# A change to a kernel

A Trainium2 kernel in raw Bass. Each change is traced through the code before it is run; then its result is given, and at the end why.

## The inputs

From the reference program:

~~~python
D_MODEL = 2048
BATCH = 1
SEQ = 256
DEPTH = 1
N_HEADS = 16
QK_NOPE_DIM = 128
QK_ROPE_DIM = 64
QK_HEAD_DIM = QK_NOPE_DIM + QK_ROPE_DIM
V_HEAD_DIM = 128
Q_LORA_RANK = 512
KV_LORA_RANK = 512
ROPE_THETA = 10000.0
Q_BLOCK = 128
POOL_WINDOWS = (2, 4, 8, 16)
POOL_GROUPS = 4
POOL_GROUP_DIM = D_MODEL // 8
POOL_WIDTH = POOL_GROUPS * POOL_GROUP_DIM
N_BRANCHES = 2
D_FF = (8 * D_MODEL + 3 * 256 - 1) // (3 * 256) * 256
EPS = 1e-6
IN_SPLITS = (Q_LORA_RANK, KV_LORA_RANK, QK_ROPE_DIM, POOL_WIDTH, N_BRANCHES * D_MODEL)
D_IN = sum(IN_SPLITS)
CHUNK = 64
SB_HEADS = 8
SB_HEAD_DIM = 128
SB_WIDTH = SB_HEADS * SB_HEAD_DIM
SGU_GROUPS = 8
SGU_GROUP_DIM = 128
SGU_WIDTH = SGU_GROUPS * SGU_GROUP_DIM
SGU_LEN = 128
D_FF_2 = 4 * D_MODEL
IN_COLS = 3 * SB_WIDTH + 2 * SGU_WIDTH + 2 * D_MODEL
_drawn_inputs = setup_inputs
def setup_inputs(seed=0):
    out = dict(first_inputs(seed))
    for name, value in second_inputs(seed + 1).items():
        if name != "x":
            out[name + "_2"] = value
    return out
def setup_inputs(seed=0):
    import zlib
    import numpy as np
    out = dict(_drawn_inputs(seed))
    spreads = {}
    factors = {'attn_norm_g': 4.413,
     'b_gate': 8.0,
     'q_a_norm_g': 8.0,
     'kv_a_norm_g': 8.0,
     'q_norm_g': 8.0,
     'k_norm_g': 8.0,
     'pool_scale': 14.532,
     'ffn_norm_g': 12.816,
     'g_q_2': 200.0,
     'g_k_2': 200.0,
     'sgu_ln_g_2': 38.384,
     'sgu_ln_b_2': 200.0,
     'b_spatial_2': 31.616,
     'g_mix_2': 5.24,
     'g_ff_2': 8.0}
    for name, (base, spread) in spreads.items():
        noise = np.random.default_rng([zlib.crc32(name.encode()), seed]).standard_normal(out[name].shape)
        drawn = base * np.exp(spread * noise) if base else spread * noise
        out[name] = __import__('jax').numpy.asarray(drawn.astype(out[name].dtype))
    for name, factor in factors.items():
        out[name] = (out[name] * factor).astype(out[name].dtype)
    return out
~~~

## The kernel

This version passes the check below. Parts that the changes do not touch are left out, as marked.

~~~python
import numpy as np
import concourse.bass as bass
from concourse import mybir
F32 = mybir.dt.float32
F32R = mybir.dt.float32r
I32 = mybir.dt.int32
ALU = mybir.AluOpType
ACT = mybir.ActivationFunctionType
AX = mybir.AxisListType
P = 128
TOK = 2
S = TOK * P
D = 2048
KC = D // P
N = 512
EPS = 1e-6
Q_RANK, KV_RANK, ROPE, POOL = 512, 512, 64, 1024
NOPE, VDIM, HEADS = 128, 128, 16
QK = NOPE + ROPE
# ... lines 20 to 26 left out
PAIRS = HEADS // 2
# ... lines 28 to 55 left out
FULL = (KC, N)
SHORT = (4, N)
SUB = [FULL, (4, 2 * QK), SHORT]
# ... lines 59 to 67 stand in the diff
    ("ffn", NB1 - 2, [FULL, FULL] + [SHORT] * 4),
    ("ffn_last", 1, [FULL, FULL] + [SHORT] * 8),
# ... lines 70 to 78 left out
class At:
    def __init__(self, name, i=0):
        gran = panel = 0
        for stage, turns, panels in PLAN:
            sizes = [k // 2 for k, _ in panels]
            if stage == name:
                break
            gran += turns * sum(sizes)
            panel += turns * len(panels)
        self.i, self.panels = i, panels
        self.gran0, self.panel0 = gran, panel
        self.starts = [sum(sizes[:p]) for p in range(len(sizes) + 1)]
        self.per = self.starts[-1]
        assert turns == 1 or self.per % (2 * RAW) == 0
    def gran(self, p, k=0):
        return self.i * self.per + (self.gran0 + self.starts[p] + k)
    def slot(self, p, k=0):
        return (self.gran0 + self.starts[p] + k) % SPLIT
    def raw_slot(self, p, k=0):
        return (self.gran0 + self.starts[p] + k) // 2 % RAW
    def loads(self, p, k=0):
        return self.i * (16 * self.per // (2 * RAW)) + 16 * ((self.gran0 + self.starts[p] + k) // (2 * RAW) + 1)
    def end(self, p):
        return self.gran(p, self.panels[p][0] // 2)
    def panel(self, p):
        return self.i * len(self.panels) + (self.panel0 + p)
    def pair(self, p):
        return (self.panel0 + p) % 2
def two_blocks(nc, x, positions, attn_norm_g, w_in, b_gate, q_a_norm_g, w_q_b, kv_a_norm_g, w_kv_b,
# ... lines 108 to 118 left out
    xres = place("xres", [P, TOK, D])
# ... lines 120 to 127 left out
    act_t = place("act_t", [P, KC, S])
# ... lines 129 to 146 left out
    def part(start, *shape):
        size = int(np.prod(shape))
        ap = arena[:, start:start + size]
        if len(shape) == 2:
            return ap.rearrange("p (a b) -> p a b", a=shape[0])
        if len(shape) == 3:
            return ap.rearrange("p (a b c) -> p a b c", a=shape[0], b=shape[1])
        return ap
# ... lines 155 to 157 left out
    gain_ckv = part(4096, N)
    junk = part(4608, N)
# ... lines 160 to 166 stand in the diff
    q_rope = part(2560, S)
    last_q_rope = part(3072, S)
    qk_x = xres[:, 0, 0:1536].rearrange("p (f n i) -> p f n i", f=4, n=12)
    qk_m = xres[:, 1, 0:1536].rearrange("p (a n i) -> p a n i", a=4, n=12)
# ... lines 171 to 173 left out
    probs = part(4096, 2, 384)
    squares = xres[:, 0, 0:TOK * 2 * QK].rearrange("p (t h d) -> p t h d", t=TOK, h=2)
# ... lines 176 to 231 left out
    pairs = [nc.alloc_psum_tensor(f"pair{i}", [P, TOK, N], F32) for i in range(2)]
    aux = nc.alloc_psum_tensor("aux", [P, 4, N], F32)
    third = aux[:, 2:4, :]
    tail_bank = [pairs[1][:, 0, :], pairs[1][:, 1, :], aux[:, 0, :]]
    sem = nc.alloc_semaphore
# ... lines 237 to 276 left out
    qk_done = sem("qk_done")
    qk_turned = sem("qk_turned")
# ... lines 279 to 284 stand in the diff
    scored = sem("scored")
    max_ready = sem("max_ready")
    exp_done = sem("exp_done")
    p_ready = sem("p_ready")
    p_turned = sem("p_turned")
    p_copied = sem("p_copied")
    av_done = sem("av_done")
    av_stored = sem("av_stored")
# ... lines 293 to 298 left out
    moving = sem("moving")
# ... lines 300 to 324 left out
    def token_rows(ap):
        return ap.rearrange("(t p) n -> p t n", p=P)
    block = nc.Block()
    with block:
        @block.sync
        def _(sp):
            def load(at, p, w, col, row0=0, groups=None):
                kch, n = at.panels[p]
                for g in range(kch // 4) if groups is None else groups:
                    k = 2 * g
                    sp.wait_ge(lo_ready, at.gran(p, k) + 2)
                    rows = w[bass.ds(row0 + g * 4 * P, 4 * P), bass.ds(col, n)]
                    sp.dma_start(raw[:, at.raw_slot(p, k), :, 0:n],
                                 rows.rearrange("(c p) n -> p c n", p=P)
                                 ).then_inc(raw_loaded[at.raw_slot(p, k)], 16)
            def move_half(n):
                sp.wait_ge(row_flipped, n + 1)
                r, f, kq = BLOCKS[n - 2]
                sp.wait_ge(lhs_ready, 8 * f + 2 * kq + 2)
                for f in range(2, 4):
                    for a in range(4):
                        sp.dma_start(turn_t[n % 2][f * 32:(f + 1) * 32, a],
# ... lines 347 to 349 left out
            for b in range(4):
                blk = slice(b * N, (b + 1) * N)
                if b == 0:
                    sp.dma_start(xres[:, 0, blk], x[0, 0:P, blk]).then_inc(x_first, 16)
                    sp.dma_start(xres[:, 1, blk], x[0, P:S, blk]).then_inc(x_loaded[0], 16)
                else:
                    sp.dma_start(xres[:, :, blk], token_rows(x[0])[:, :, blk]).then_inc(x_loaded[b], 16)
                if b < 2:
                    rows = w1[b * 4 * P:(b + 1) * 4 * P, COL_POOL:COL_POOL + N].rearrange("(c p) n -> p c n", p=P)
                    sp.dma_start(raw[:, b, 0:2, :], rows[:, 0:2]).then_inc(raw_first[b], 16)
                    sp.dma_start(raw[:, b, 2:4, :], rows[:, 2:4]).then_inc(raw_loaded[b], 16)
                else:
                    load(at, 0, w1, COL_POOL, groups=[b])
            for p, col in enumerate((COL_POOL + N, COL_KR, 0, COL_KV)):
                load(at, p + 1, w1, col)
# ... lines 365 to 372 stand in the diff
                sp.wait_ge(qk_flipped, u)
                for f in range(2, 4):
# ... lines 375 to 395 stand in the diff
            load(at, 1, w_out[0], N, groups=[0])
            move_half(3)
            load(at, 1, w_out[0], N, groups=[1, 2, 3])
            for p in range(2, 4):
                load(at, p, w_out[0], p * N)
            at = At("ffn_first")
            load(at, 0, w_ffn_gate[0], 0)
            load(at, 1, w_ffn_up[0], 0, groups=[0])
            move_half(7)
            load(at, 1, w_ffn_up[0], 0, groups=[1, 2, 3])
            def ffn_block(at, i):
                load(at, 0, w_ffn_gate[0], i * N + N)
                load(at, 1, w_ffn_up[0], i * N + N)
                for j in range(4):
                    load(at, 2 + j, w_ffn_down[0], j * N, i * N)
            with sp.Fori(0, NB1 - 2) as i:
                ffn_block(At("ffn", i), i)
            ffn_block(At("ffn_last"), NB1 - 2)
            for j in range(4):
                load(At("ffn_last"), 6 + j, w_ffn_down[0], j * N, (NB1 - 1) * N)
            starts = (0, SB, COL_VS, COL_U, 2 * SB)
            at = At("in2")
            load(at, 0, w2, 0, groups=[0])
# ... lines 419 to 452 left out
            last = At("ffn2_last")
            for j in range(3):
                sp.wait_ge(evac_done, last.panel(5 + j) + 1 + EVAC_CREDIT)
                sp.dma_start(token_rows(out[0])[:, :, j * N:(j + 1) * N],
                             xres[:, :, j * N:(j + 1) * N]).then_inc(out_done, 16)
            for n, (t, c0, c1) in enumerate(TAIL):
                sp.wait_ge(tail_rows, n + 1)
                sp.dma_start(out[0, t * P:(t + 1) * P, c0:c1], xres[:, t, c0:c1]).then_inc(out_done, 16)
            sp.wait_ge(out_done, (3 + len(TAIL)) * 16)
        @block.gpsimd
        def _(pool):
            def to_all(dst, row, what):
                pool.dma_start(dst, row.partition_broadcast(P)).then_inc(loaded[what], 16)
# ... lines 466 to 488 left out
            with pool.Fori(1, PAIRS) as u:
                pool.wait_ge(bias_used, u)
                to_all(bias, b_gate[0, bass.ds(u * N, N)], "bias")
                pool.wait_ge(qk_flipped, u)
                pool.sem_inc(moving, 1)
                for f in range(2):
# ... lines 495 to 500 stand in the diff
                    pool.wait_ge(moved_taken, b)
                pool.sem_inc(moving, 1)
                for f in range(4):
                    for a in range(4):
                        pool.dma_start(dst[f * 32:(f + 1) * 32, a], src[a * 32:(a + 1) * 32, f]
# ... lines 506 to 543 left out
        def _(act):
            def hi(at, p, k0, k1, after_panel=None):
                for k in range(k0, k1):
                    width = at.panels[p][1] if after_panel is None else after_panel
                    act.wait_ge(raw_loaded[at.raw_slot(p, k)], at.loads(p, k))
                    act.wait_ge(gran_used, at.gran(p, k) + 1)
                    h = (at.gran0 + at.starts[p] + k) % 2
                    nc.scalar.activation(w_hi[:, at.slot(p, k), :, 0:width],
                                         raw[:, at.raw_slot(p, k), 2 * h:2 * h + 2, 0:width],
                                         ACT.Copy).then_inc(hi_ready, 1)
            def panel_done(at, p):
                act.wait_ge(gran_used, at.end(p) + SPLIT)
            def root(n_before, dst, src):
                act.wait_ge(ms_ready, n_before + 1)
                nc.scalar.activation(dst, src, ACT.Sqrt).then_inc(rms_ready, 1)
            def squares_of(b, at=None, p=None):
# ... lines 560 to 565 left out
                if b == 3:
                    act.sem_inc(sumsq, 1)
# ... lines 568 to 572 left out
            def first_half(b):
                act.wait_ge(raw_first[b], 16)
                act.wait_ge(gran_used, at.gran(0, 2 * b) + 1)
                nc.scalar.activation(w_hi[:, at.slot(0, 2 * b), :, :], raw[:, b, 0:2, :],
                                     ACT.Copy).then_inc(hi_ready, 1)
            def scaled_pieces(kq):
                for p in (2 * kq, 2 * kq + 1):
                    t = p % 2
                    act.wait_ge(scaled, p + 1)
                    nc.scalar.activation(lhs_hi[:, 4 * kq:4 * kq + 4, t * P:(t + 1) * P],
                                         mix[:, t, kq * N:(kq + 1) * N].rearrange("p (c t) -> p c t", c=4),
                                         ACT.Copy).then_inc(lhs_hi_ready, 1)
            def moved_block(n, kq, free):
# ... lines 586 to 589 left out
                nc.scalar.activation(hid_rows(lhs_hi, 4 * kq), turn_t[n % 2].rearrange("p a n i -> p n a i"),
                                     ACT.Copy).then_inc(lhs_hi_ready, 2)
            def refill(kq):
                nc.scalar.activation(lhs_hi[:, 4 * kq:4 * kq + 4, :], act_t[:, 4 * kq:4 * kq + 4, :],
                                     ACT.Copy).then_inc(lhs_hi_ready, 1)
            def bridge(r, at, p, nxt, between=None):
# ... lines 596 to 601 left out
                if between is not None:
                    between()
                hi(nxt, 0, 4, 7)
                moved_block(n + 3, 3, at.gran(p, 8) + SPLIT)
# ... lines 606 to 613 stand in the diff
            hi(at, 0, 3, 5)
            scaled_pieces(2)
# ... lines 616 to 631 left out
            def low_squares(p):
# ... lines 633 to 637 left out
                act.sem_inc(sumsq, 1)
            for p in range(2, 5):
                hi(at, p, 0, 4)
                if p == 4:
# ... lines 642 to 646 left out
                    act.sem_inc(kr_sq, 1)
# ... lines 648 to 673 left out
            def moved_low():
                act.wait_ge(low_moved, 512)
                for b in range(2):
                    nc.scalar.activation(hid_rows(low_hi, 4 * b), low_t[b].rearrange("p a n i -> p n a i"),
                                         ACT.Copy).then_inc(low_hi_ready, 2)
            def attend_a(u):
                root(u + 2, inv, inv)
            def attend_b(u):
                act.wait_ge(qk_moved_pool, u * 128)
                act.wait_ge(qk_moved_sp, u * 128)
                def moved_rows(n0, n1):
                    return qk_m[:, :, n0:n1, :].rearrange("p a n i -> p n a i")
                nc.scalar.activation(q_tn.rearrange("p h (t a i) -> p (h t) a i", t=TOK, a=4), moved_rows(0, 4),
                                     ACT.Copy)
                nc.scalar.activation(q_rope.rearrange("p (t a i) -> p t a i", t=TOK, a=4), moved_rows(8, 10),
                                     ACT.Copy)
                for h in range(2):
                    own = slice(h * ROPE, (h + 1) * ROPE)
                    nc.scalar.activation(k_rope[own, h, :].rearrange("p (t a i) -> p t a i", t=TOK, a=4),
                                         qk_m[own, :, 10:12, :].rearrange("p a n i -> p n a i"), ACT.Copy)
                act.drain().then_inc(qk_copied, 1)
            def last_b():
                act.wait_ge(qk_turned, 1)
                nc.scalar.activation(q_tn, aux[:, 0, :].rearrange("p (h t) -> p h t", h=2), ACT.Copy)
                nc.scalar.activation(k_tn, aux[:, 1, :].rearrange("p (h t) -> p h t", h=2), ACT.Copy)
                nc.scalar.activation(last_q_rope, aux[:, 2, 0:S], ACT.Copy)
                for h in range(2):
                    own = slice(h * ROPE, (h + 1) * ROPE)
                    nc.scalar.activation(k_rope[own, h, :], aux[own, 3, 0:S], ACT.Copy)
                act.drain().then_inc(qk_copied, 1)
            def attend_c(u):
                act.wait_ge(max_ready, u)
                for h in range(2):
                    for t in range(TOK):
                        c = slice(0, P) if t == 0 else slice(P, 3 * P)
                        nc.scalar.activation(probs[:, h, c], probs[:, h, c], ACT.Exp,
# ... lines 710 to 739 stand in the diff
                if has_last:
                    attend_b(u)
                hi(at, p + 2, 0, 2)
                if last:
                    panel_done(at, p)
                    refill(0)
                act.wait_ge(gate_in, u + 1)
                nc.scalar.activation(gate_tmp, gate_tmp, ACT.Sigmoid).then_inc(gate_out, 1)
                if has_last:
                    attend_c(u)
# ... lines 750 to 780 stand in the diff
            refill(3)
            hi(at, 0, 14, 24)
# ... lines 783 to 792 left out
            def hid_turn(b, c0=0, first=0):
                act.wait_ge(moved, (b + first) * 256 + 256)
                nc.scalar.activation(hid_rows(low_hi, c0), turn_out.rearrange("p a n i -> p n a i"),
                                     ACT.Copy).then_inc(hid_hi_ready, 1)
# ... lines 797 to 802 left out
            act.sem_inc(hid_ready, 1)
# ... lines 804 to 853 left out
            def qk_moved(b):
                act.wait_ge(moved, 256 * (T_QK + b + 1))
                nc.scalar.activation(hid_rows(qk_t, 4 * b), turn_out.rearrange("p a n i -> p n a i"),
                                     ACT.Copy).then_inc(moved_taken, 1)
# ... lines 858 to 860 left out
            for p in range(1, 10):
# ... lines 862 to 875 left out
                elif p <= 8:
                    dst = vs if p <= 6 else us
# ... lines 878 to 881 left out
                    if p == 6:
                        act.wait_ge(moved, 256 * (T_WS + 1))
                        nc.scalar.activation(ws_t.rearrange("p g (a i) -> p g a i", a=4),
                                             turn_out.rearrange("p a n i -> p n a i"),
                                             ACT.Copy).then_inc(moved_taken, 1)
# ... lines 887 to 892 left out
                else:
                    values2(at, 8)
                    hi(at, 9, 4, 6)
                    def gated_half(b):
                        act.wait_ge(moved, 256 * (T_US + b + 1))
                        nc.scalar.activation(hid_rows(act_t, 4 * b), us_t.rearrange("p a n i -> p n a i"),
                                             ACT.Copy).then_inc(moved_taken, 1)
# ... lines 900 to 908 left out
            def head2(at, p, head, last=False):
# ... lines 910 to 919 left out
                nc.scalar.activation(z_hi[:], z_pos, ACT.Copy).then_inc(z_hi_ready, 1)
# ... lines 921 to 940 left out
                act.wait_ge(av_done, head + PAIRS + 1)
                nc.scalar.activation(act_t[:, bass.ds(head + 8, 1), :].rearrange("p a t -> p (a t)"),
                                     aux[:, 2, 0:S], ACT.Copy)
                act.drain().then_inc(av_stored, 1)
# ... lines 945 to 984 left out
        def _(dve):
            v = nc.vector
            def lo(at, p, k0, k1, width=None):
                for k in range(k0, k1):
                    n = at.panels[p][1] if width is None else width
                    h = (at.gran0 + at.starts[p] + k) % 2
                    dve.wait_ge(hi_ready, at.gran(p, k) + 1)
                    v.tensor_tensor(w_lo[:, at.slot(p, k), :, 0:n],
                                    raw[:, at.raw_slot(p, k), 2 * h:2 * h + 2, 0:n],
                                    w_hi[:, at.slot(p, k), :, 0:n].bitcast(F32),
                                    ALU.subtract).then_inc(lo_ready, 1)
            def panel_done(at, p):
                dve.wait_ge(gran_used, at.end(p) + SPLIT)
            def inverse_root(n_roots, dst, src, count, between=None):
                v.tensor_scalar(dst, src, 1.0 / count, EPS, ALU.mult, ALU.add).then_inc(ms_ready, 1)
# ... lines 1000 to 1004 left out
            def x_norm(n_sums, n_roots):
# ... lines 1006 to 1009 left out
                dve.sem_inc(x_inv_ready, 1)
# ... lines 1011 to 1015 left out
            def refill(n_hi, kq):
                dve.wait_ge(lhs_hi_ready, n_hi + kq + 1)
                c = slice(4 * kq, 4 * kq + 4)
                v.tensor_tensor(lhs_lo[:, c, :], act_t[:, c, :], lhs_hi[:, c, :].bitcast(F32),
                                ALU.subtract).then_inc(lhs_ready, 2)
# ... lines 1021 to 1094 left out
            dve.sem_inc(lo_ready, LO_CREDIT)
            dve.sem_inc(evac_done, EVAC_CREDIT)
# ... lines 1097 to 1171 left out
            with dve.Fori(0, 2) as i:
                at = At("pool", i)
                for p in range(2):
                    lo(at, p, 4, 8)
                    panel_done(at, p)
                    v.tensor_copy(mix[:, :, bass.ds(i * (2 * N) + p * N, N)], pairs[at.pair(p)][:]
# ... lines 1178 to 1187 left out
            def attend_a(u, between=None):
# ... lines 1189 to 1194 left out
                if between is not None:
                    between()
                v.tensor_tensor(k_rows[:, :, :, 0:NOPE], k_rows[:, :, :, 0:NOPE], per_head(inv, 4, NOPE),
                                ALU.mult)
# ... lines 1199 to 1209 stand in the diff
                for n, rows in ((8, q_rope_rows), (10, k_rope_rows)):
                    v.transpose(qk_x[:, :, n:n + 2, :].rearrange("p f n i -> p n f i"),
                                rows.rearrange("p t h d -> p t (h d)"))
                dve.drain().then_inc(qk_flipped, 1)
            def attend_c(u, between=None):
                dve.wait_ge(scored, u)
                v.scalar_tensor_tensor(probs, aux[:, 0:2, 0:384], SM_SCALE,
                                       causal.unsqueeze(1).broadcast_to([P, 2, 384]), ALU.mult, ALU.add)
                dve.drain()
                v.tensor_reduce(row_max[:, 0:2], probs[:, :, 0:P], AX.X, ALU.max)
                v.tensor_reduce(row_max[:, 2:4], probs[:, :, P:3 * P], AX.X, ALU.max)
                dve.drain()
                v.tensor_scalar(row_max, row_max, -1.0, None, ALU.mult).then_inc(max_ready, 1)
                if between is not None:
                    between()
                dve.wait_ge(exp_done, u)
                v.reciprocal(row_inv, row_sum)
                dve.drain()
                v.tensor_tensor(probs[:, :, 0:P], probs[:, :, 0:P],
                                row_inv[:, 0:2].unsqueeze(2).broadcast_to([P, 2, P]), ALU.mult)
# ... lines 1230 to 1239 stand in the diff
                lo(at, p + 1, 0, 2)
                lo(at, p + 2, 0, 1)
# ... lines 1242 to 1245 left out
                                           bias, ALU.mult, ALU.add)
                dve.drain().then_inc(evac_done, 1)
# ... lines 1248 to 1254 stand in the diff
                v.tensor_reduce(ss[:, 0:4].rearrange("p (t h) -> p t h", t=TOK), squares, AX.X, ALU.add)
                dve.drain().then_inc(q_sq, 1)
                qp = pairs[at.pair(p + 1)][:, :, 0:2 * QK].rearrange("p t (h d) -> p t h d", h=2)
                v.tensor_tensor(q_rows, qp, gain_q.unsqueeze(1).unsqueeze(1).broadcast_to([P, TOK, 2, QK]),
                                ALU.mult)
# ... lines 1260 to 1267 stand in the diff
                v.tensor_tensor(m, m, gate_tmp, ALU.mult)
                dve.wait_ge(kv_sq, u + 1)
                v.tensor_reduce(ss[:, 4:8].rearrange("p (t h) -> p t h", t=TOK), squares[:, :, :, 0:NOPE],
                                AX.X, ALU.add)
                kp = pairs[at.pair(p + 2)][:].rearrange("p t (h d) -> p t h d", h=2)[:, :, :, 0:NOPE]
                dve.wait_ge(v_taken, u + 1)
                v.tensor_tensor(k_rows[:, :, :, 0:NOPE], kp,
                                gain_k[:, 0:NOPE].unsqueeze(1).unsqueeze(1).broadcast_to([P, TOK, 2, NOPE]),
                                ALU.mult)
                dve.drain().then_inc(evac_done, 1)
# ... lines 1278 to 1289 stand in the diff
                v.tensor_tensor(a, a, pairs[pair][:], ALU.mult)
                dve.drain().then_inc(evac_done, 1)
                v.tensor_tensor(m, m, a, ALU.add)
                dve.drain()
            def add_x(at, p, col, pair=None):
                panel_done(at, p)
                xs = xres[:, :, col:col + N]
                ps = pairs[at.pair(p) if pair is None else pair][:]
# ... lines 1298 to 1300 left out
            attend_a(PAIRS, lambda: lo(at, 0, 4, 5))
            attend_b(None)
            lo(at, 0, 5, 10)
            attend_c(PAIRS)
            lo(at, 0, 10, 14)
            dve.sem_inc(evac_done, 2)
            dve.wait_ge(av_stored, PAIRS)
            refill(8, 3)
            dve.sem_inc(side_go, 1)
# ... lines 1310 to 1323 left out
                add_branch(at.pair(5), 3 * N)
            bridge(12, 0, at, 5, At("out"), last_branch)
# ... lines 1326 to 1332 stand in the diff
                flip_rows(n)
# ... lines 1334 to 1347 left out
            def flip(b, src, dst=turn_in):
                if b is not None:
                    dve.wait_ge(moved, b * 256)
                v.transpose(dst.rearrange("p f n i -> p n f i"), src).then_inc(flipped, 1)
# ... lines 1352 to 1359 left out
            def times_up(at, p, b):
# ... lines 1361 to 1365 left out
                dve.sem_inc(hid_ready, 1)
                flip(b, by_chunk(hid))
            dve.drain()
            dve.sem_inc(side_go, 1)
# ... lines 1370 to 1408 left out
            dve.sem_inc(qk2_sq, 1)
            at = At("in2")
            dve.drain()
            dve.sem_inc(side_go, 1)
# ... lines 1413 to 1434 left out
            def panel_taken(n):
                dve.wait_ge(gelu_done, n)
                dve.sem_inc(evac_done, 1)
# ... lines 1438 to 1486 left out
            def head2(at, p, head, last=False):
# ... lines 1488 to 1516 left out
                dve.wait_ge(gate_out, head + PAIRS + 1)
                dve.sem_inc(evac_done, 1)
# ... lines 1519 to 1524 left out
            dve.wait_ge(av_stored, 2 * PAIRS)
# ... lines 1526 to 1530 left out
            dve.sem_inc(side_go, 1)
# ... lines 1532 to 1553 left out
            def relu_square(at, b, src):
# ... lines 1555 to 1559 left out
                dve.sem_inc(hid_ready, 1)
# ... lines 1561 to 1588 left out
        def _(pe):
            def granule(at, p, k, left, c0, ps, start=True, stop=True, low_part=None):
                kch, n = at.panels[p]
                hi_t, lo_t = left
                s = at.slot(p, k)
                parts = [(c, t, c0 + 2 * k + c, slice(t * P, (t + 1) * P)) for c in range(2) for t in range(TOK)]
                pe.wait_ge(hi_ready, at.gran(p, k) + 1)
                for c, t, ch, tok in parts:
                    nc.tensor.matmul(ps[:, t, 0:n], hi_t[:, ch, tok], w_hi[:, s, c, 0:n],
                                     start=start and k == 0 and c == 0, stop=False)
                if low_part is not None:
                    pe.wait_ge(lhs_ready, low_part)
                for c, t, ch, tok in parts:
                    nc.tensor.matmul(ps[:, t, 0:n], lo_t[:, ch, tok], w_hi[:, s, c, 0:n], start=False, stop=False)
                pe.wait_ge(lo_ready, at.gran(p, k) + 1 + LO_CREDIT)
                for c, t, ch, tok in parts:
                    mm = nc.tensor.matmul(ps[:, t, 0:n], hi_t[:, ch, tok], w_lo[:, s, c, 0:n], start=False,
                                          stop=stop and 2 * k + c == kch - 1)
                mm.then_inc(gran_used, 1)
            def bank_free(at, p):
                pe.wait_ge(evac_done, at.panel(p) - 1 + EVAC_CREDIT)
            def gemm(at, p, left, c0=0, groups=None, ps=None, start=True, stop=True):
                ps = pairs[at.pair(p)] if ps is None else ps
                kch = at.panels[p][0]
                groups = range(kch // 4) if groups is None else groups
                if groups[0] == 0:
                    bank_free(at, p)
                for g in groups:
                    granule(at, p, 2 * g, left, c0, ps, start, stop)
                    granule(at, p, 2 * g + 1, left, c0, ps, start, stop)
            wide, low = (lhs_hi, lhs_lo), (low_hi, low_lo)
# ... lines 1620 to 1650 left out
            def first_granule(k):
# ... lines 1652 to 1664 left out
                for c, t, ch, tok in parts:
                    mm = nc.tensor.matmul(ps[:, t, :], lhs_hi[:, ch, tok], w_lo[:, s, c, :], start=False,
                                          stop=ch == KC - 1)
                mm.then_inc(gran_used, 1)
# ... lines 1669 to 1677 left out
            dst = pairs[at.pair(2)][:, 0, 0:S]
            for k in range(KC // 2):
                pe.wait_ge(lo_ready, at.gran(2, k) + 1 + LO_CREDIT)
                s = at.slot(2, k)
                for c in range(2):
# ... lines 1683 to 1685 left out
                    mm = nc.tensor.matmul(dst, w_hi[:, s, c, 0:P], lhs_lo[:, ch, :], start=False,
                                          stop=ch == KC - 1)
                mm.then_inc(gran_used, 1)
# ... lines 1689 to 1697 left out
            for c in range(8):
                dst = aux[:, c // 2, (c % 2) * S:(c % 2 + 1) * S]
                ch = slice(c * P, (c + 1) * P)
                nc.tensor.matmul(dst, u_rows[:, 0, ch], pool_a[:, c // 2, 0:S], start=True, stop=False)
                mm = nc.tensor.matmul(dst[:, P:S], u_rows[:, 1, ch], pool_a[:, c // 2, S:S + P],
                                      start=False, stop=True)
                if c % 2:
                    mm.then_inc(pool_mm, 1)
            gemm(at, 4, wide)
            pe.wait_ge(pool_out, 1)
            for j in range(8):
                dst = aux[:, j // 2, (j % 2) * S:(j % 2 + 1) * S]
                g, d = j // 2, j % 2
                for c in range(2):
                    mm = nc.tensor.matmul(dst, w_grp[:, g, c, d * P:(d + 1) * P], act_t[:, 2 * g + c, :],
                                          start=c == 0, stop=c == 1)
                if j % 2:
                    mm.then_inc(pool_mm, 1)
            with pe.Fori(0, 2) as i:
                for p in range(2):
                    for g in range(2):
                        pe.wait_ge(low_ready, 4 * g + 4)
# ... lines 1720 to 1725 stand in the diff
                        turn(aux[:, 0, c], q_rows[:, t, h, 0:NOPE])
                        turn(aux[:, 1, c], k_rows[:, t, h, 0:NOPE])
# ... lines 1728 to 1731 left out
            def score(u, last=False):
                pe.wait_ge(qk_copied, u)
                parts = [(h, t, slice(t * P, (2 * t + 1) * P)) for h in range(2) for t in range(TOK)]
                for h, t, c in parts:
                    if last:
# ... lines 1737 to 1742 left out
                                         start=t == 0, stop=False)
                for h, t, c in parts:
# ... lines 1745 to 1786 stand in the diff
            granule(at, 0, 4, wide, 0, pairs[at.pair(0)], stop=False)
            turn_qk()
            granule(at, 0, 5, wide, 0, pairs[at.pair(0)], stop=False)
            score(PAIRS, True)
            bank_free(at, 1)
# ... lines 1792 to 1800 stand in the diff
            for p in range(2):
                gemm(at, 2 + p, wide, KC - 4, start=False)
            gemm(at, 4, wide)
            gemm(at, 5, wide)
            at = At("out")
            gemm_after(at, 2, 12)
            for p in range(1, 4):
                gemm(at, p, wide)
            at = At("ffn_first")
            gemm_after(at, 3, 20)
            gemm(at, 1, wide)
            def block(at, i, last=False):
                gemm(at, 0, wide)
                gemm(at, 1, wide)
                pe.wait_ge(moved_taken, i + 1)
                for j in range(4):
                    gemm(at, 2 + j, low)
            with pe.Fori(0, NB1 - 2) as i:
# ... lines 1819 to 1826 left out
            def spatial():
                pe.wait_ge(ln_done, 1)
                for g in range(GROUPS):
                    mm = nc.tensor.matmul(aux[:, g // 2, (g % 2) * S:(g % 2 + 1) * S].rearrange("p (t d) -> p t d", t=TOK),
                                          ws_t[:, g, :], vs[:, :, g * P:(g + 1) * P], start=True, stop=True)
                    if g % 2:
                        mm.then_inc(sgu_mm, 1)
# ... lines 1834 to 1838 left out
            def head2(at, p, head):
# ... lines 1840 to 1856 left out
                nc.tensor.matmul(aux[:, 2, P:S], v_head[:, 1, :], att[:, S:S + P], start=False, stop=True
                                 ).then_inc(av_done, 1)
# ... lines 1859 to 1896 left out
            for n, (t, c0, c1) in enumerate(TAIL):
                tok, cs = slice(t * P, (t + 1) * P), slice(c0 - 3 * N, c1 - 3 * N)
                for ch in range(4):
# ... lines 1900 to 1903 left out
                    mm = nc.tensor.matmul(ps, low_lo[:, 4 + ch, tok], w_hi[:, s, c, cs], start=False, stop=ch == 3)
                mm.then_inc(tail_mm, 1)
# ... lines 1906 to 1910 left out
def shape_constants():
# ... lines 1912 to 1923 left out
    dst = np.arange(S)[None, :]
    for g, w in enumerate(POOL_WINDOWS):
        lo = np.maximum(dst + 1 - w, 0)
# ... lines 1927 to 1944 left out
~~~

## The check

Each version is built for the chip and then run in the instruction-level simulator with its race detector on. The run must end, and the outputs must be finite and agree with the reference within bounds. A version can fail by a data race, a semaphore race, a deadlock, NaN or inf, wrong values, a read of memory that it has not written, or a refusal by the build. The simulator fills memory that was never written with NaN and refuses most reads of bytes that still belong to an earlier tile.

## Change 1, to the kernel above

~~~diff
--- before.py
+++ after.py
@@ -59,9 +59,9 @@
 PLAN = [
     ("in", 1, [FULL, FULL, (KC, P), FULL, FULL]),
     ("pool", 2, [(8, N), (8, N)]),
-    ("heads_first", 1, SUB),
-    ("heads", (PAIRS - 2) // 2, SUB + SUB),
-    ("heads_last", 1, SUB),
+    ("heads_first", 1, SUB + SUB),
+    ("heads", (PAIRS - 4) // 2, SUB + SUB),
+    ("heads_last", 1, SUB + SUB),
     ("attn_o", 1, [(KC - 4, N)] * 2 + [SHORT] * 2 + [FULL] * 2),
     ("out", 1, [FULL] * 4),
     ("ffn_first", 1, [FULL, FULL]),
@@ -160,7 +160,9 @@
     kr_t = part(0, S)
     q_rows = part(0, TOK, 2, QK)
     k_rows = part(768, TOK, 2, QK)
-    v_rows = part(1536, TOK, 2, VDIM)
+    v_rows = [xres[:, 0, 1536:2048].rearrange("p (t h d) -> p t h d", t=TOK, h=2), part(1536, TOK, 2, VDIM)]
+    p_x = xres[:, 0, 768:1536].rearrange("p (f n i) -> p f n i", f=4, n=6)
+    p_m = part(2048, 4, 6, 32)
     q_tn = part(2048, 2, S)
     k_tn = part(2560, 2, S)
     p_t = part(2048, 2, 384)
@@ -279,6 +281,9 @@
     qk_flipped = sem("qk_flipped")
     qk_moved_pool = sem("qk_moved_pool")
     qk_moved_sp = sem("qk_moved_sp")
+    p_flipped = sem("p_flipped")
+    p_moved_pool = sem("p_moved_pool")
+    p_moved_sp = sem("p_moved_sp")
     v_taken = sem("v_taken")
     x_again = sem("x_again")
     qk_copied = sem("qk_copied")
@@ -365,8 +370,16 @@
             with sp.Fori(0, 2) as i:
                 for p in range(2):
                     load(At("pool", i), p, w_pool_o[0], i * (2 * N) + p * N)
-            def sub(at, p, u):
+            def move_p(u):
+                sp.wait_ge(p_flipped, u)
+                for f in range(2, 4):
+                    for a in range(4):
+                        sp.dma_start(p_m[f * 32:(f + 1) * 32, a], p_x[a * 32:(a + 1) * 32, f]
+                                     ).then_inc(p_moved_sp, 16)
+            def sub(at, p, u, has_values=True):
                 load(at, p, w1, u * N + COL_GATE)
+                if has_values:
+                    move_p(u - 1)
                 load(at, p + 1, w_q_b[0], u * (2 * QK))
                 load(at, p + 2, w_kv_b[0], (u * P) * 4)
             def move_qk(u):
@@ -375,21 +388,28 @@
                     for a in range(4):
                         sp.dma_start(qk_m[f * 32:(f + 1) * 32, a], qk_x[a * 32:(a + 1) * 32, f]
                                      ).then_inc(qk_moved_sp, 16)
-            sub(At("heads_first"), 0, 0)
-            with sp.Fori(0, (PAIRS - 2) // 2) as i:
+            sub(At("heads_first"), 0, 0, False)
+            sub(At("heads_first"), 3, 1, False)
+            move_qk(1)
+            with sp.Fori(0, (PAIRS - 4) // 2) as i:
                 for s in range(2):
-                    sub(At("heads", i), 3 * s, i * 2 + (1 + s))
-                    move_qk(i * 2 + (1 + s))
-            sub(At("heads_last"), 0, PAIRS - 1)
-            move_qk(PAIRS - 1)
+                    sub(At("heads", i), 3 * s, i * 2 + (2 + s))
+                    move_qk(i * 2 + (2 + s))
+            for s in range(2):
+                sub(At("heads_last"), 3 * s, PAIRS - 2 + s)
+                move_qk(PAIRS - 2 + s)
             at = At("attn_o")
-            for p in range(2):
-                load(at, p, w_attn_o[0], p * N)
+            load(at, 0, w_attn_o[0], 0)
+            load(at, 1, w_attn_o[0], N, groups=[0])
+            move_p(PAIRS - 1)
+            load(at, 1, w_attn_o[0], N, groups=[1, 2])
             for p in range(2):
                 load(at, 2 + p, w_attn_o[0], p * N, (KC - 4) * P)
             load(at, 4, w_attn_o[0], 2 * N)
             sp.wait_ge(qk_done, 1)
-            sp.dma_start(xres[:, :, 0:1536], token_rows(x[0])[:, :, 0:1536]).then_inc(x_again, 16)
+            sp.wait_ge(av_done, PAIRS - 1)
+            sp.dma_start(xres[:, 0, :], x[0, 0:P, :]).then_inc(x_again, 16)
+            sp.dma_start(xres[:, 1, 0:1536], x[0, P:S, 0:1536]).then_inc(x_again, 16)
             load(at, 5, w_attn_o[0], 3 * N)
             at = At("out")
             load(at, 0, w_out[0], 0)
@@ -495,6 +515,12 @@
                     for a in range(4):
                         pool.dma_start(qk_m[f * 32:(f + 1) * 32, a], qk_x[a * 32:(a + 1) * 32, f]
                                        ).then_inc(qk_moved_pool, 16)
+                pool.wait_ge(p_flipped, u)
+                pool.sem_inc(moving, 1)
+                for f in range(2):
+                    for a in range(4):
+                        pool.dma_start(p_m[f * 32:(f + 1) * 32, a], p_x[a * 32:(a + 1) * 32, f]
+                                       ).then_inc(p_moved_pool, 16)
             def move(b, first=False, src=turn_in, dst=turn_out):
                 pool.wait_ge(flipped, b + 1)
                 if not first:
@@ -606,8 +632,8 @@
                 hi(nxt, 0, 7, 8)
             act.sem_inc(gran_used, SPLIT)
             at = At("in")
+            first_half(0)
             scaled_pieces(0)
-            first_half(0)
             hi(at, 0, 1, 2)
             first_half(1)
             scaled_pieces(1)
@@ -710,30 +736,31 @@
                                              bias=row_max[:, 2 * t + h:2 * t + h + 1],
                                              accum_out=row_sum[:, 2 * t + h:2 * t + h + 1])
                 act.drain().then_inc(exp_done, 1)
-            def attend_d(u):
-                act.wait_ge(p_turned, u)
+            def attend_d():
+                act.wait_ge(p_turned, 1)
                 nc.scalar.activation(p_t, aux[:, 2:4, 0:384], ACT.Copy).then_inc(p_copied, 1)
             def attend_e(u):
                 act.wait_ge(av_done, u)
-                nc.scalar.activation(act_t[:, bass.ds(u * 2 - 2, 2), :],
+                nc.scalar.activation(act_t[:, 2 * u - 2:2 * u, :] if isinstance(u, int) else act_t[:, bass.ds(u * 2 - 2, 2), :],
                                      aux[:, 0, :].rearrange("p (h t) -> p h t", h=2), ACT.Copy
                                      ).then_inc(av_stored, 1)
             def rows_q(at, p, u):
                 panel_done(at, p)
                 nc.scalar.activation(squares, pairs[at.pair(p)][:, :, 0:2 * QK].rearrange(
                     "p t (h d) -> p t h d", h=2), ACT.Square).then_inc(q_sq, 1)
-            def rows_kv(at, p, u, has_last):
+            def rows_kv(at, p, u, odd):
                 panel_done(at, p)
                 kv = pairs[at.pair(p)][:].rearrange("p t (h d) -> p t h d", h=2)
                 act.wait_ge(q_sq, u * 2 + 2)
                 nc.scalar.activation(squares[:, :, :, 0:NOPE], kv[:, :, :, 0:NOPE], ACT.Square).then_inc(kv_sq, 1)
-                if has_last:
-                    act.wait_ge(av_done, u)
-                nc.scalar.activation(v_rows, kv[:, :, :, NOPE:NOPE + VDIM], ACT.Copy).then_inc(v_taken, 1)
-            def sub(at, p, u, has_last, last=False):
+                nc.scalar.activation(v_rows[odd], kv[:, :, :, NOPE:NOPE + VDIM], ACT.Copy).then_inc(v_taken, 1)
+            def sub(at, p, u, has_last, odd, has_values, last=False):
                 if has_last:
                     attend_a(u)
-                hi(at, p, 4, 8)
+                hi(at, p, 4, 6)
+                if has_values:
+                    attend_e(u - 1)
+                hi(at, p, 6, 8)
                 if not has_last:
                     moved_low()
                 hi(at, p + 1, 0, 2)
@@ -750,31 +777,31 @@
                 hi(at, p + 2, 2, 3, N)
                 rows_q(at, p + 1, u)
                 hi(at, p + 2, 3, 4, N)
-                if has_last:
-                    attend_d(u)
                 if last:
                     refill(1)
                 hi(at, p + 2, 4, 5, N)
-                rows_kv(at, p + 2, u, has_last)
-                if has_last:
-                    attend_e(u)
+                rows_kv(at, p + 2, u, odd)
                 hi(at, p + 2, 5, 6, N)
                 if last:
                     act.drain()
                     refill(2)
-            sub(At("heads_first"), 0, 0, False)
-            with act.Fori(0, (PAIRS - 2) // 2) as i:
+            sub(At("heads_first"), 0, 0, False, 0, False)
+            sub(At("heads_first"), 3, 1, True, 1, False)
+            with act.Fori(0, (PAIRS - 4) // 2) as i:
                 for s in range(2):
-                    sub(At("heads", i), 3 * s, i * 2 + (1 + s), True)
-            sub(At("heads_last"), 0, PAIRS - 1, True, True)
+                    sub(At("heads", i), 3 * s, i * 2 + (2 + s), True, s, True)
+            for s in range(2):
+                sub(At("heads_last"), 3 * s, PAIRS - 2 + s, True, s, True, s == 1)
             at = At("attn_o")
             attend_a(PAIRS)
-            hi(at, 0, 4, 8)
+            hi(at, 0, 4, 6)
+            attend_e(PAIRS - 1)
+            hi(at, 0, 6, 8)
             last_b()
             hi(at, 0, 8, 10)
             attend_c(PAIRS)
             hi(at, 0, 10, 12)
-            attend_d(PAIRS)
+            attend_d()
             hi(at, 0, 12, 14)
             attend_e(PAIRS)
             act.drain()
@@ -1199,11 +1226,14 @@
                 v.tensor_tensor(k_rope_rows, krr[:].unsqueeze(2).broadcast_to([P, TOK, 2, ROPE]),
                                 per_head(inv, 4, ROPE), ALU.mult)
                 dve.drain()
-            def attend_b(u):
+            def attend_b(u, has_values=False):
                 rope(q_rope_rows, q_rows[:, :, :, NOPE:QK], rope_a, rope_b, 2)
                 if u is None:
                     dve.sem_inc(qk_done, 1)
                     return
+                if has_values:
+                    dve.wait_ge(p_moved_pool, (u - 1) * 128)
+                    dve.wait_ge(p_moved_sp, (u - 1) * 128)
                 for n, rows in ((0, q_rows), (4, k_rows)):
                     v.transpose(qk_x[:, :, n:n + 4, :].rearrange("p f n i -> p n f i"),
                                 rows[:, :, :, 0:NOPE].rearrange("p t h d -> p h t d"))
@@ -1230,10 +1260,18 @@
                 v.tensor_tensor(probs[:, :, P:3 * P], probs[:, :, P:3 * P],
                                 row_inv[:, 2:4].unsqueeze(2).broadcast_to([P, 2, 2 * P]), ALU.mult)
                 dve.drain().then_inc(p_ready, 1)
-            def sub(at, p, u, has_last, last=False):
+                if between is not None:
+                    v.transpose(p_x.rearrange("p f n i -> p n f i"), probs.rearrange("p h (b d) -> p (h b) d", b=3)
+                                ).then_inc(p_flipped, 1)
+            def sub(at, p, u, has_last, has_values, last=False):
+                def in_between():
+                    lo(at, p + 2, 1, 2)
+                    if last:
+                        dve.wait_ge(av_stored, PAIRS - 2)
+                        refill(8, 0)
                 if has_last:
                     attend_a(u)
-                    attend_b(u)
+                    attend_b(u, has_values)
                 lo(at, p, 4, 8)
                 if not has_last:
                     moved_low()
@@ -1248,7 +1286,7 @@
                 dve.sem_inc(gate_in, 1)
                 dve.sem_inc(bias_used, 1)
                 if has_last:
-                    attend_c(u, lambda: lo(at, p + 2, 1, 2))
+                    attend_c(u, in_between)
                 else:
                     lo(at, p + 2, 1, 2)
                 dve.wait_ge(q_sq, u * 2 + 1)
@@ -1260,8 +1298,6 @@
                 dve.drain().then_inc(evac_done, 1)
                 lo(at, p + 2, 2, 4, N)
                 if last:
-                    dve.wait_ge(av_stored, PAIRS - 2)
-                    refill(8, 0)
                     refill(8, 1)
                 dve.wait_ge(gate_out, u + 1)
                 m = mix[:, :, bass.ds(u * N, N)]
@@ -1278,12 +1314,14 @@
                 lo(at, p + 2, 4, 6, N)
                 if last:
                     refill(8, 2)
-            sub(At("heads_first"), 0, 0, False)
+            sub(At("heads_first"), 0, 0, False, False)
             dve.wait_ge(mix_ones, 1)
-            with dve.Fori(0, (PAIRS - 2) // 2) as i:
+            sub(At("heads_first"), 3, 1, True, False)
+            with dve.Fori(0, (PAIRS - 4) // 2) as i:
                 for s in range(2):
-                    sub(At("heads", i), 3 * s, i * 2 + (1 + s), True)
-            sub(At("heads_last"), 0, PAIRS - 1, True, True)
+                    sub(At("heads", i), 3 * s, i * 2 + (2 + s), True, True)
+            for s in range(2):
+                sub(At("heads_last"), 3 * s, PAIRS - 2 + s, True, True, s == 1)
             def add_branch(pair, col):
                 a = mix[:, :, bass.ds(col + D, N)]
                 m = mix[:, :, bass.ds(col, N)]
@@ -1326,7 +1364,7 @@
             def out_panels(at, nxt, n_hi, n, n_gains):
                 lo(at, 0, 8, 12)
                 if n_gains == 1:
-                    dve.wait_ge(x_again, 16)
+                    dve.wait_ge(x_again, 32)
                 add_x(at, 0, 0)
                 dve.wait_ge(loaded["gain"], 16 * n_gains)
                 gained(0)
@@ -1720,6 +1758,7 @@
                         gemm(At("pool", i), p, low, groups=[g])
             def turn_qk():
                 pe.wait_ge(qk_done, 1)
+                pe.wait_ge(av_stored, PAIRS - 1)
                 for t in range(TOK):
                     for h in range(2):
                         c = slice(h * S + t * P, h * S + (t + 1) * P)
@@ -1745,42 +1784,55 @@
                     mm = nc.tensor.matmul(aux[:, h, c], (last_q_rope if last else q_rope)[:, t * P:(t + 1) * P],
                                           k_rope[:, h, 0:(t + 1) * P], start=False, stop=t == 1)
                 mm.then_inc(scored, 1)
-            def turn_p(u):
-                pe.wait_ge(p_ready, u)
+            def turn_p():
+                pe.wait_ge(p_ready, PAIRS)
                 for h in range(2):
                     for b in range(3):
                         ins = turn(aux[:, 2 + h, b * P:(b + 1) * P], probs[:, h, b * P:(b + 1) * P])
                 ins.then_inc(p_turned, 1)
-            def values(u):
-                pe.wait_ge(p_copied, u)
+            def last_values():
+                pe.wait_ge(p_copied, 1)
+                vr = v_rows[1]
                 for h in range(2):
                     dst = aux[:, 0, h * S:(h + 1) * S]
-                    nc.tensor.matmul(dst, v_rows[:, 0, h, :], p_t[:, h, 0:S], start=True, stop=False)
-                    mm = nc.tensor.matmul(dst[:, P:S], v_rows[:, 1, h, :], p_t[:, h, S:S + P],
+                    nc.tensor.matmul(dst, vr[:, 0, h, :], p_t[:, h, 0:S], start=True, stop=False)
+                    mm = nc.tensor.matmul(dst[:, P:S], vr[:, 1, h, :], p_t[:, h, S:S + P],
                                           start=False, stop=True)
                 mm.then_inc(av_done, 1)
-            def sub(at, p, u, has_last):
-                gemm(at, p, wide)
+            def values(u, odd):
+                pe.wait_ge(p_moved_pool, u * 128)
+                pe.wait_ge(p_moved_sp, u * 128)
+                vr = v_rows[odd]
+                for h in range(2):
+                    dst = aux[:, 0, h * S:(h + 1) * S]
+                    nc.tensor.matmul(dst.rearrange("p (n a i) -> p n a i", a=4, i=32), vr[:, 0, h, :],
+                                     p_m[:, :, 3 * h:3 * h + 2, :].rearrange("p a n i -> p n a i"),
+                                     start=True, stop=False)
+                    mm = nc.tensor.matmul(dst[:, P:S].rearrange("p (a i) -> p a i", a=4), vr[:, 1, h, :],
+                                          p_m[:, :, 3 * h + 2, :], start=False, stop=True)
+                mm.then_inc(av_done, 1)
+            def sub(at, p, u, has_last, odd, has_values):
+                gemm(at, p, wide, groups=[0])
+                if has_values:
+                    values(u - 1, odd)
+                gemm(at, p, wide, groups=[1, 2, 3])
                 if has_last:
                     score(u)
                 else:
                     pe.wait_ge(low_ready, 12)
                 gemm(at, p + 1, low)
-                bank_free(at, p + 2)
-                granule(at, p + 2, 0, low, 4, pairs[at.pair(p + 2)])
-                if has_last:
-                    turn_p(u)
-                granule(at, p + 2, 1, low, 4, pairs[at.pair(p + 2)])
-                if has_last:
-                    values(u)
-            sub(At("heads_first"), 0, 0, False)
-            with pe.Fori(0, (PAIRS - 2) // 2) as i:
+                gemm(at, p + 2, low, 4)
+            sub(At("heads_first"), 0, 0, False, 0, False)
+            sub(At("heads_first"), 3, 1, True, 1, False)
+            with pe.Fori(0, (PAIRS - 4) // 2) as i:
                 for s in range(2):
-                    sub(At("heads", i), 3 * s, i * 2 + (1 + s), True)
-            sub(At("heads_last"), 0, PAIRS - 1, True)
+                    sub(At("heads", i), 3 * s, i * 2 + (2 + s), True, s, True)
+            for s in range(2):
+                sub(At("heads_last"), 3 * s, PAIRS - 2 + s, True, s, True)
             at = At("attn_o")
             pe.wait_ge(lhs_ready, 10)
             gemm(at, 0, wide, groups=[0], stop=False)
+            values(PAIRS - 1, 0)
             pe.wait_ge(lhs_ready, 12)
             gemm(at, 0, wide, groups=[1], stop=False)
             pe.wait_ge(lhs_ready, 14)
@@ -1792,9 +1844,9 @@
             granule(at, 1, 0, wide, 0, pairs[at.pair(1)], stop=False)
             granule(at, 1, 1, wide, 0, pairs[at.pair(1)], stop=False)
             granule(at, 1, 2, wide, 0, pairs[at.pair(1)], stop=False)
-            turn_p(PAIRS)
+            turn_p()
             granule(at, 1, 3, wide, 0, pairs[at.pair(1)], stop=False)
-            values(PAIRS)
+            last_values()
             granule(at, 1, 4, wide, 0, pairs[at.pair(1)], stop=False)
             granule(at, 1, 5, wide, 0, pairs[at.pair(1)], stop=False)
             pe.wait_ge(lhs_ready, 16)
~~~

### Trace

1. Hunks, in order.
- `PLAN`: heads split into 2 + 2×2 + 2 subs.
- Layout: `v_rows` becomes two buffers (xres[:,0,1536:2048] and arena 1536..2047). `p_x` is xres[:,0,768:1536], `p_m` is arena 2048..2815.
- Three semaphores `p_flipped`, `p_moved_pool`, `p_moved_sp`.
- SP: `move_p`, the reload of x as two DMAs behind `av_done`.
- Pool: 8 more DMAs per trip.
- ACT: `first_half(0)` moves before `scaled_pieces(0)`; `attend_d` is last-only; `attend_e(u-1)` moves into the next sub; `rows_kv` loses its `av_done` wait.
- DVE: `attend_b` waits for the P moves; `attend_c` transposes `probs`; `refill(8,0)` moves into `in_between`; `x_again` goes to 32.
- PE: `turn_qk` waits `av_stored`; `values` reads `p_m`; `last_values` keeps the old path.

2. Granule numbering. `SUB` has 8+2+2 = 12 granules. Old total: 12+3·24+12 = 96. New: 24+2·24+24 = 96. The looped stage keeps `per` = 24 and 6 panels, so the assert and `pair` parity stay. Sub numbers: 0,1; i·2+2+s gives 2..5; then 6,7. In the last sub, p+2 = 5 with k = 2..5 lands on the first four granules of `attn_o`, as wanted.

3. Is the P transpose right? DVE works on 32×32 blocks, so p_x[32a+r, f, n, i] = probs[32a+i, n, 32f+r]. The DMA puts that in p_m[32f+r, a, n, i], so partition is key and (a,i) is query. n = 3h+b, with b=0: queries 0, keys 0; b=1: queries 1, keys 0; b=2: queries 1, keys 1. `values` takes `3*h:3*h+2` against `vr[:,0]` and `3*h+2` against `vr[:,1]` into `dst[P:S]`. This equals the old `p_t[:, h, 0:S]` and `S:S+P`. Shapes [P,2,4,32] agree on both sides, and (h b) merges because 384 = 3·128.

4. Which v buffer? `values(u-1, odd)` in sub u treats pair u-2, and odd = u mod 2. u=2 reads pair 0 from buffer 0; u=7 reads pair 5 from buffer 1; `values(PAIRS-1, 0)` reads pair 6; `last_values` reads pair 7 from `v_rows[1]`. Parities match.

5. The removed `act.wait_ge(av_done, u)`: can `rows_kv(u)` overwrite live values? It overwrites pair u-2, read by `values(u-1)`. ACT has already run `attend_e(u-1)`, which waits `av_done` u-1, earlier in the same sub. For the read, v of pair u-2 was written in ACT sub u-2; `exp_done` of u-1 follows an `act.drain()`, then DVE, `p_flipped`, and the moves PE waits on. Ordered both ways.

6. `p_m` shares bytes with `q_tn` (2048..2559) and `q_rope` (2560..2815). `move_p(u)` starts after `p_flipped` u, after DVE's `wait_ge(scored, u)`, so `score(u)` has read them. `attend_b(u+1)` rewrites them after `attend_e(u)` saw `av_done` u. In `attn_o`, `attend_e(PAIRS-1)` precedes `last_b`. Unprinted arena parts (rope temporaries among them) cannot be checked.

7. `p_x` overlaps `qk_x` columns 768..1535 but not `squares` (0..767). Writing it in `attend_c(u)`: the QK moves were awaited by ACT before `qk_copied`, then `scored`. Rewriting `qk_x` in `attend_b(u+1)`: closed by `dve.wait_ge(p_moved_pool, (u - 1) * 128)` and its SP twin.

8. Counts. Each queue issues 2·4 DMAs of 16 = 128 per u. `p_flipped` rises only where `between` is given, u=1..7. SP calls `move_p(1..6)` in subs 2..7 and 7 in `attn_o`; Pool loops 1..7. Batch u+1 cannot begin before DVE has waited for batch u, so no wait can be met by a mixture. PE's `values(u)` precedes `score(u+1)`, which precedes `p_flipped` u+1. For the reload, both DMAs must land for 32.

9. PSUM bank 0 of aux. `values(u-1)` follows DVE's read of the scores through `p_flipped`. `score(u)` follows ACT's read of the result: `qk_copied` u is on a drain after `attend_e(u-1)`. `turn_qk` adds `av_stored` PAIRS-1. Within `values`, h=1's `start` clears the bank's bits only after h=0's two matmuls finished, and the Trainium skill's PSUM page says bits, not data, are cleared. No conflict found.

10. Could SP's new wait lock? In sub u SP loads the gate panel, then waits `p_flipped` u-1. DVE reaches that with panels of sub u-1, all issued before. PE stops in `values(u-1)` after two gate granules; ACT has `hi(at,p,4,6)` before `attend_e`, needing a ring of at least four granules. `SPLIT` is unprinted; the gate granules k=0..3 already converted ahead in the previous sub fit that size. DVE's `attend_b(u)` waits on moves that depend only on the gate load and `p_flipped`.

11. The last sub: `in_between` waits `av_stored` 6. That comes from `attend_e(6)` early in ACT's sub 7, fed by `move_p(6)`. `refill(8,0)` wants ACT's `refill(0)`, which sits before ACT's `attend_c`, and `max_ready` precedes `between`. No cycle. `lhs_lo` is rewritten only after `panel_done(at,p)`. `refill(2)` has a drain and follows `attend_e(6)`; `refill(3)` follows `attend_e(7)` and `attend_e(8)` with a drain.

12. Reload of x. It covers `qk_m`, `p_x`, `squares` and `v_rows[0]`. `av_done` 7 implies the moves and pair 6's v are consumed; `qk_done` follows DVE's reads of `squares`. Column 1536 upward of token 0 is now restored by `x[0, 0:P, :]`. SP's wait is after `move_p(7)`, so `values(7)` is not starved. `add_x` waits 32.

13. The swap `first_half(0)`/`scaled_pieces(0)`: the former waits only on a DMA and a credit given one line earlier by `act.sem_inc(gran_used, SPLIT)`. Harmless.

14. `p_turned` and `p_copied` now end at 1 instead of 8. Printed `head2` lines use `av_done` and `gate_out` with offset PAIRS, and a DVE line after them waits `av_stored` for `2 * PAIRS`; the first block's totals of the three stay 8; some lines of `head2` are left out, as are any waits on `moving`. `turn_p` waits `p_ready` 8, reached by eight `attend_c`.

15. Operand types: v in xres joins p in the arena in one matmul. DVE already transposes arena rows into xres and ACT copies xres back without bitcasts, which points to one dtype; the declarations of `arena` and `place` are unprinted.

16. Weighing: no fault follows from the printed lines. The riskiest new access is the DMA into `p_m` over `q_tn`, closed by `dve.wait_ge(scored, u)` before and `act.wait_ge(av_done, u)` after. The remaining doubt is in unprinted arena parts and second-block semaphore uses. The version is expected to pass.

Verdict before the run: it passes the check (chance of passing: 82 in 100).

### Result

The version passed the check. It also gave the right result on a Trainium2 chip.

## Why change 1 passed

A near version failed with a data race:

~~~text
PsumBankConflict: PSUM bank conflict (core 0): PE WRITE(aux) and the earlier Activation READ(aux) both use PSUM bank 4, partitions 0-31, and nothing orders them: the earlier instruction is Activation instruction #308 and engine PE is only synchronized with Activation instructions through #306.
Prior Instruction I-2444 : ACT Activation wait:S[av_done]>=7 out=[dt.float32@act_t_57_set+3072:[[4096, 128], [1, 512]]] in=[dt.float32@aux_set:[[2048, 128], [1, 512]], 0, 1, 0] func=ActivationFunctionType.Copy  update:S[av_stored]++1
[cut]
~~~

From that version to this one:

~~~diff
--- before.py
+++ after.py
@@ -1759,4 +1759,5 @@
             def turn_qk():
                 pe.wait_ge(qk_done, 1)
+                pe.wait_ge(av_stored, PAIRS - 1)
                 for t in range(TOK):
                     for h in range(2):
~~~

The easiest place to break is the seam from `values(PAIRS - 1, 0)` to `turn_qk()`. Both write `aux[:, 0, ...]` from PE, and in between ACT's `attend_e(PAIRS - 1)` must read the result out. In the looped subs the next writer of that bank is `score(u)`, whose `qk_copied` wait sits behind a drain that follows `attend_e(u-1)`. `turn_qk` has no such wait: `qk_done` comes from DVE and says nothing about ACT's copy. The added `pe.wait_ge(av_stored, PAIRS - 1)` supplies it.

The near version lacks only that line. Its message names the ACT copy with `av_done>=7` and output offset 3072, which is 12 × 256: `act_t` from chunk 2·7 − 2 = 12, so `attend_e(7)`. PE is synchronized through #306 and the copy is #308. This fits ACT's order: `hi(at, 0, 4, 6)` gives two conversions, then the copy. PE's `granule(at, 0, 4, ...)` waits for the first of them only. The PE writer is not named; it is likely the first `turn(aux[:, 0, c], ...)`.

The message and the Trainium skill's PSUM page give the same rule: PE and ACT touching one bank and quadrant need an order.

The trace in hindsight. The forecast was right. Step 9 decided it: "`turn_qk` adds `av_stored` PAIRS-1" names the line whose absence makes the near version fail, though it does not show that `qk_done` alone leaves ACT's copy unordered. In step 13 `act.sem_inc(gran_used, SPLIT)` stands two lines above `first_half(0)`, not one, which changes nothing. Recounted: 96 granules before and after, 128 per queue and trip, `move_p` 1 to 6 in subs 2 to 7 and then 7, buffer parity, and a ring of at least four granules.

Step 6 (other arena parts), step 10 (`SPLIT`), step 14 (`moving`, parts of `head2`) and step 15 (one dtype, inferred) rested on left-out lines or a guess. The pass shows that none of these doubts breaks the run.

To carry over. When a PSUM result's copy-out is moved later, find the next PE write to that bank on every path, the peeled tail included, and check that PE's wait there follows the copy, on the copying engine's own semaphore or through an engine that has itself waited for the copy, since a wait on a third engine need not cover the copy.
